# A change to a kernel

A Trainium2 kernel in Tile. Each change is traced through the code before it is run; then its result is given, and at the end why.

## The inputs

From the reference program:

~~~python
D_MODEL = 2048
BATCH = 1
SEQ = 512
DEPTH = 1
N_META = 16
ATTN_WIDTH = D_MODEL // 2
CONV_WIDTH = D_MODEL - ATTN_WIDTH
HEAD_DIM = 128
N_ATTN_HEADS = ATTN_WIDTH // HEAD_DIM
CONV_K = 3
D_FF = -(-(8 * D_MODEL) // (3 * 256)) * 256
Q_BLOCK = 128
IN_COLS = 3 * ATTN_WIDTH + 3 * CONV_WIDTH
EPS = 1e-6
kernel_name = "hymba_stickbreak_shortconv_swiglu"
_drawn_inputs = setup_inputs
def setup_inputs(seed: int = 0) -> dict:
    key = jax.random.key(seed)
    ks = jax.random.split(key, 16)
    f32 = jnp.float32
    def gain(k, shape):
        return 1.0 + 0.02 * jax.random.normal(k, shape, f32)
    return {
        "x": jax.random.normal(ks[0], (BATCH, SEQ, D_MODEL), f32),
        "meta_tokens": jax.random.normal(ks[1], (N_META, D_MODEL), f32),
        "g_mix": gain(ks[2], (DEPTH, D_MODEL)),
        "w_in": jax.random.normal(ks[3], (DEPTH, D_MODEL, IN_COLS), f32) * D_MODEL ** -0.5,
        "g_q": gain(ks[4], (DEPTH, HEAD_DIM)),
        "g_k": gain(ks[5], (DEPTH, HEAD_DIM)),
        "conv_w": jax.random.normal(ks[6], (DEPTH, CONV_K, CONV_WIDTH), f32) * CONV_K ** -0.5,
        "g_attn_out": gain(ks[7], (DEPTH, ATTN_WIDTH)),
        "g_conv_out": gain(ks[8], (DEPTH, CONV_WIDTH)),
        "w_out": jax.random.normal(ks[9], (DEPTH, D_MODEL, D_MODEL), f32) * D_MODEL ** -0.5,
        "g_ffn": gain(ks[10], (DEPTH, D_MODEL)),
        "w_gate": jax.random.normal(ks[11], (DEPTH, D_MODEL, D_FF), f32) * D_MODEL ** -0.5,
        "w_up": jax.random.normal(ks[12], (DEPTH, D_MODEL, D_FF), f32) * D_MODEL ** -0.5,
        "w_down": jax.random.normal(ks[13], (DEPTH, D_FF, D_MODEL), f32) * D_FF ** -0.5,
    }
def setup_inputs(seed=0):
    import zlib
    import numpy as np
    out = dict(_drawn_inputs(seed))
    spreads = {}
    factors = {'g_q': 8.0, 'g_k': 8.0, 'g_attn_out': 5.297, 'g_conv_out': 5.618, 'g_ffn': 5.113}
    for name, (base, spread) in spreads.items():
        noise = np.random.default_rng([zlib.crc32(name.encode()), seed]).standard_normal(out[name].shape)
        drawn = base * np.exp(spread * noise) if base else spread * noise
        out[name] = __import__('jax').numpy.asarray(drawn.astype(out[name].dtype))
    for name, factor in factors.items():
        out[name] = (out[name] * factor).astype(out[name].dtype)
    return out
~~~

## The kernel

This version passes the check below. Parts that the changes do not touch are left out, as marked.

~~~python
import math
from contextlib import ExitStack, nullcontext
import concourse.bass as bass
import concourse.tile as tile
from concourse import mybir
from concourse.masks import make_identity
from concourse._compat import with_exitstack
F32 = mybir.dt.float32
F32R = mybir.dt.float32r
AF = mybir.ActivationFunctionType
ALU = mybir.AluOpType
PSUM = bass.MemoryType.PSUM
P = 128
D = 2048
SEQ = 512
META = 16
L = META + SEQ
HEADS = 8
FF = 5632
KT = D // P
FT = FF // P
CHUNKS = (4, 6, 6, 6)
T2 = SEQ // 2
EPS = 1e-6
Q0 = [0, 112, 240, 368, 496]
@with_exitstack
def hybrid_layer(ctx: ExitStack, tc: tile.TileContext, xT, w_in, w_out, w_gu, w_down, vecs, out):
    nc = tc.nc
    ve, sc, gp, pe = nc.vector, nc.scalar, nc.gpsimd, nc.tensor
    def open_pool(name, bufs=1, **kw):
        return tc.alloc_tile_pool(name=name, bufs=bufs, reuse_waits="tile", **kw)
    keep = ctx.enter_context(tc.tile_pool(name="keep", bufs=1))
    hpool = open_pool("hpool", side="right")
    sw = open_pool("sw", side="right")
    npool = open_pool("npool", side="right")
    rpool = open_pool("rpool", side="right")
    const = open_pool("const", side="right")
    tmp = open_pool("tmp", side="right")
    pp = open_pool("pp", 2, space=PSUM)
    sm = open_pool("sm", 4, space=PSUM)
    n_tmp = [0]
    def t512(cols=SEQ, tag="t", bufs=6):
        n_tmp[0] += 1
        return tmp.tile([P, cols], F32, tag=tag, bufs=bufs, name=f"tmp{n_tmp[0]}")
    def small(name):
        return sm.tile([P, 512], F32, tag="sm", name=name)
    vec = keep.tile([P, 75], F32, name="vec")
    nc.scalar.dma_start(vec, vecs)
    sc.preload_act_table_set("natural_log_exp_and_others")
    g_mix, g_ffn = vec[:, 0:16], vec[:, 16:32]
    g_att, g_cnv = vec[:, 32:40], vec[:, 40:48]
    g_q, g_k = vec[:, 48:49], vec[:, 49:50]
    cw = vec[:, 50:74]
    ones = const.tile([P, P], F32, name="ones")
    ve.memset(ones, 1.0)
    one = const.tile([P, 1], F32, name="one")
    ve.memset(one, 1.0)
    warm = small("warm")
    for i in range(10):
        pe.matmul(warm[:, :P], ones, ones, start=True, stop=True)
    ident = const.tile([P, P], F32, name="ident")
    make_identity(nc, ident)
    later = const.tile([P, P], F32, name="later")
    gp.affine_select(
        out=later, in_=ones, pattern=[[-1, P]], compare_op=ALU.is_gt, fill=0.0, base=0,
        channel_multiplier=1,
    )
    carry = const.tile([P, P], F32R, name="carry")
    ve.tensor_copy(carry, later)
    ve.tensor_copy(carry[0:1, :], ones[0:1, :])
    ones_r = keep.tile([P, P], F32R, name="ones_r")
    ve.tensor_copy(ones_r, ones)
    later_r = const.tile([P, P], F32R, name="later_r")
    ve.tensor_copy(later_r, later)
    gq_s = const.tile([P, 1], F32, name="gq_s")
    ve.tensor_scalar(gq_s, g_q, 1.0 / math.sqrt(P), None, ALU.mult)
    acc_h = hpool.tile([P, SEQ], F32, name="acc_h")
    hpool.tile([P, 24], F32, name="pad_h")
    sw_in = sw.tile([P, 6 * 8 * P], F32, name="sw_in")
    sw_split = sw.tile([P, 6 * 8 * P], F32R, name="sw_split")
    def w_place(t, n, i):
        return t[:, i * n * P : (i + 1) * n * P]
    FIRST = ((0, 2), (2, 4), (4, 8), (8, 12), (12, 16))
    CB = 2
    OUT_TILES = [k + 8 * half for k in range(8) for half in (1, 0)]
    groups_w = [
        [w_in[c, b] for c in (*(c + j for j in range(1, HEADS) for c in (8, 0, 16)), 32, 40, *range(24, 24 + CB)) for b in range(2)],
        [w_out[OUT_TILES[2 * i + t], b] for i in range(KT // 2) for t, b in (((0, 0), (1, 0), (0, 1), (1, 1)) if not i else ((0, 0), (0, 1), (1, 0), (1, 1)))],
    ]
    pairs = []
    for j in range(1, HEADS):
        pairs.append((8, [w_in[c + j, b] for b in range(2) for c in (32, 40)]))
        if j >= CB and j % 2:
            pairs.append((8, [w_in[c, b] for b in range(2) for c in (23 + j, 24 + j)]))
    CONV = len(pairs)
    def gate_up(f):
        return 8, [w_gu[n, f, k] for k in range(2) for n in range(2)]
    def two_down(j, n):
        return 2 * n, [
            w_down[4 * j + m : 4 * j + m + 3 : 2, k, :, : n * P].rearrange("t p c -> p t c") for k in range(2) for m in range(2)
        ]
    for f in range(FT):
        pairs.append(gate_up(f))
    k0 = CHUNKS[0]
    for j in range(KT // 4):
        pairs.append(two_down(j, k0))
    for n in CHUNKS[1:]:
        for j in range(KT // 2):
            pairs.append((n, [w_down[2 * j + m, k][:, k0 * P : (k0 + n) * P] for k in range(2) for m in range(2)]))
        k0 += n
    QUADS = ("11", "12", "22", "21")
    SIX = CONV + FT + KT // 4
    pieces = [("first", a, b) for a, b in FIRST for _ in range(3)]
# ... lines 114 to 119 left out
    S_AHEAD = 2
    READ_FIRST = (*range(CONV + 9, CONV + 13), *range(CONV + FT, SIX))
    latest, opened, cast, put_off, behind = [None], [None], [None], [], []
    def load_first(i):
        _, a, b = pieces[i]
        at = w_place(sw_in, 8, 4 - i % 3 * 2 + a // 8)
        raws.append(at[:, a % 8 * P : (a % 8 + b - a) * P])
        src = w_in[(8, 0, 16)[i % 3], a // 8][:, a % 8 * P : (a % 8 + b - a) * P]
        tc.keep_in_program_order(nc.sync.dma_start(raws[i], src))
    def quad_place(i, q):
        m = QUADS.index(q)
        return w_place(sw_in, pairs[i][0], m if i < SIX else (4 * (i - SIX) + m) % 6)
    def load_quad(i, q):
        if i < len(pairs):
            n, srcs = pairs[i]
            quads[i, q] = quad_place(i, q)
            src, dst = srcs[("11", "12", "21", "22").index(q)], quads[i, q]
            if len(src.shape) == 3:
                dst = dst.rearrange("p (t c) -> p t c", t=2)
            nc.sync.dma_start(dst, src)
    def load_wide(g, i):
        if i < len(groups_w[g]):
            wide[g, i] = w_place(sw_in, 8, i % 4)
            return nc.sync.dma_start(wide[g, i], groups_w[g][i])
        load_quad((0, CONV)[g], QUADS[i % 4])
    def load_next(i, q):
        m = QUADS.index(q)
        if i == CONV - 1:
            load_wide(1, m)
        elif i < SIX:
            load_quad(i + 1, q)
            if i + 1 == SIX and m == 3:
                load_quad(SIX + 1, QUADS[0])
        else:
            load_quad(i + 1 + (m + 2) // 4, QUADS[(m + 2) % 4])
    def split_quad(src, n, half=None, later=False):
        if half is None:
            at = (len(split_w) + 2) % (S_AHEAD + 1) * 16 * P
            hi, lo = (sw_split[:, at + i * n * P : at + (i + 1) * n * P] for i in range(2))
        else:
            at = half * 8 * P
            hi, lo = (sw_split[:, at + i * 4 * P : at + (i * 4 + n) * P] for i in range(2))
        cast[0] = sc.copy(hi, src)
        def low():
            latest[0] = ve.tensor_tensor(lo, src, hi.bitcast(F32), ALU.subtract)
        if not later:
            low()
        split_w.append((hi, lo))
        return low
    def add_quads(i, name, a, b):
        n = pairs[i][0]
        sums[name] = w_place(sw_in, n, (4 if n == 8 else 6) + ((name == "t3") ^ i % 2))
        return ve.tensor_tensor(sums[name], a, b, ALU.add)
    def add_t3(i, b):
        t3 = add_quads(i, "t3", b["12"], b["22"])
        if i == CONV + 1:
            tc.keep_in_program_order(t3)
        load_next(i, "12")
    def add_last(i, b):
        ve.tensor_tensor(sums["t2"], sums["t2"], b["21"], ALU.add)
        load_next(i, "21")
    FIRST_ORDER = (5, 0, 1, 2, 3, 4, 6)
    def read_first(i):
        return tc.issue_after(opened[0].ins) if i in READ_FIRST else nullcontext()
    def prepare():
        kind, i, s = pieces[len(split_w)]
        with tc.high_priority():
# ... lines 187 to 193 left out
            if kind == "wide":
                low = split_quad(wide[i, s], 8, later=True)
                first = behind.pop(0) if behind else None
                with tc.issue_after(first.ins) if first else nullcontext():
# ... lines 198 to 204 left out
            if s == 0:
                if i - 1 in (0, CONV):
                    low = split_quad(b["11"], n, later=True)
                    def rest():
                        low()
                        if i - 1 == CONV:
                            add_quads(i, "t1", b["11"], b["12"])
                        load_next(i, "11")
# ... lines 213 to 220 left out
            elif s == 1:
                with read_first(i - 1):
                    split_quad(sums["t1"], n)
                    sums["t2"] = sums["t1"]
                    latest[0] = ve.tensor_tensor(sums["t2"], sums["t2"], b["22"], ALU.add)
                    if not swapped:
                        add_t3(i, b)
# ... lines 228 to 249 left out
    def next_w():
        ahead = max(min(n_first, used[0] + 6), used[0] + 1 + S_AHEAD)
        if used[0] < n_first:
            ahead = min(ahead, n_first + 1)
        while len(split_w) < min(len(pieces), ahead):
            if n_first < len(split_w) <= n_first + S_AHEAD:
                with tc.issue_after(read_q0[3].ins):
                    prepare()
            else:
                prepare()
        used[0] += 1
        return split_w[used[0] - 1]
    waiting = []
    def after(k_tiles, work):
        waiting.append([k_tiles, work])
    def tick():
        for w in waiting:
            w[0] -= 1
        while any(w[0] <= 0 for w in waiting):
            w = next(w for w in waiting if w[0] <= 0)
            waiting.remove(w)
            w[1]()
    def product_steps(parts, acts, n):
        k, last = 0, n - 1
        while k <= last:
            hi, lo = next_w()
            ws = [(hi[:, a : a + P], lo[:, a : a + P]) for a in range(0, hi.shape[-1], P)]
            for n_part, (ps, a, b) in enumerate(parts):
                for i, (wh, wl) in enumerate(ws):
                    ah, al = acts[k + i]
                    pe.matmul(ps, wh, ah[:, a:b], start=k + i == 0, stop=False)
                    for w, x in ((wl, ah), (wh, al)) if used[0] <= n_first else ((wh, al), (wl, ah)):
                        pe.matmul(ps, w, x[:, a:b], start=False, stop=k + i == last and x is (al if used[0] <= n_first else ah))
                    if (n_part * len(ws) + i + 1) % len(parts) == 0:
                        tick()
            k += len(ws)
            yield
    def product(parts, acts):
        for _ in product_steps(parts, acts, len(acts)):
            pass
    def split(hi, lo, src, eng=ve):
        return sc.copy(hi, src), eng.tensor_tensor(lo, src, hi.bitcast(F32), ALU.subtract)
    def rsqrt(dst, v, n, y=None, t=None, eng=ve, times=None):
        y = t512(n, "r", 3) if y is None else y
        t = t512(n, "r", 3) if t is None else t
        sc.activation(y[:, :n], v, AF.Ln)
        sc.activation(y[:, :n], y[:, :n], AF.Exp, scale=-0.5)
        last = sc.activation(t[:, :n], y[:, :n], AF.Square)
        if times is not None:
            eng.tensor_tensor(y[:, :n], y[:, :n], times, ALU.mult)
        eng.scalar_tensor_tensor(t[:, :n], t[:, :n], -0.5, v, ALU.mult, ALU.mult)
        return last, eng.scalar_tensor_tensor(dst, t[:, :n], 1.5, y[:, :n], ALU.add, ALU.mult)
    def square_sum(acc, src, first, s=None, eng=gp):
        if first:
            sc.activation(acc, src, AF.Square)
        else:
            s = t512(src.shape[-1], "r", 3)[:, : src.shape[-1]] if s is None else s
            sc.activation(s, src, AF.Square)
            eng.tensor_tensor(acc, acc, s, ALU.add)
    dram = ctx.enter_context(tc.tile_pool(name="dram", bufs=1, space=bass.MemoryType.DRAM))
    accp = open_pool("accp")
    xpool = open_pool("xpool", KT, side="right")
    H = L // 2
    n_tiles = [npool.tile([P, 2, L + 48], F32R, name=f"n{k}")[:, :, 4:] for k in range(KT)]
    n_parts = [[t[:, part] for part in range(2)] for t in n_tiles]
    npool.tile([P, 52], F32, name="pad_n")
    n_hl = []
    accs = [rpool.tile([P, L], F32, name=f"acc_x{i}") for i in range(2)]
    acc = accs[0]
    ms, r, eps_r2, r2 = accs[1], rpool.tile([P, L], F32, name="r"), accs[1], acc
    def x_scale():
        ve.tensor_tensor(acc, acc, accs[1], ALU.add)
        for a in (0, H):
            ps = small(f"ssx{a}")
            pe.matmul(ps[:, :H], ones, acc[:, a : a + H], start=True, stop=True)
            ve.tensor_scalar(ms[:, a : a + H], ps[:, :H], 1.0 / D, EPS, ALU.mult, ALU.add)
        rsqrt(r, ms, L)
        gp.tensor_scalar(eps_r2, ms, EPS, 0.0, ALU.mult, ALU.add)
        gp.tensor_tensor(r2, r, r, ALU.mult)
    xts = []
    def load_x(k):
        xts.append(xpool.tile([P, L], F32, tag="xt", name=f"xt{k}"))
        nc.sync.dma_start(xts[k], xT[k])
    def split_x(k):
        nh, nl = (t[:, :L] for t in n_parts[k])
        g = g_mix[:, k : k + 1]
        sc.activation(nh, xts[k], AF.Copy, scale=g)
        ve.scalar_tensor_tensor(nl, xts[k], g, nh.bitcast(F32), ALU.mult, ALU.subtract)
        n_hl.append((nh, nl))
    def square_x(k):
        if k < 2:
            sc.activation(accs[k], xts[k], AF.Square)
        else:
            s = t512(L, "r", 3)
            sc.activation(s, xts[k], AF.Square)
            ve.tensor_tensor(accs[k % 2], accs[k % 2], s, ALU.add)
    def flat(ps):
        return ps.rearrange("p a b -> p (a b)")[:, T2 - META : T2 - META + L]
    def parts_of_all(ps):
        n = T2 + META
        return [(ps[:, 0, T2 - META :], 0, n), (ps[:, 1, :T2], n, L)]
    def two(t):
        return t.rearrange("p (a b) -> p a b", a=2)
    def read_qk(ps, g, cols):
        raw = t512(L, "e", 2)[:, :cols]
        s = t512(L, "e2", 2)[:, :cols]
        sc.activation(s, ps, AF.Square)
        last = sc.activation(raw, ps, AF.Copy, scale=g)
        return raw, s, cols, last
    pk0 = pp.tile([P, 2, 512], F32, tag="pp", name="pk0")
    pq0 = small("pq0")
    pv0 = pp.tile([P, 2, 512], F32, tag="pp", name="pv0")
    steps = [
        product_steps(parts_of_all(pk0), n_hl, KT),
        product_steps([(pq0, META, L)], n_hl, KT),
        product_steps(parts_of_all(pv0), n_hl, KT),
    ]
    for a, b in FIRST:
        if not a:
            load_x(0)
        for i in range(3):
            load_first(len(raws))
        for k in range(max(a, 1), b):
            load_x(k)
    for a, b in FIRST:
        for k in range(a, b):
            split_x(k)
        for step in steps:
            next(step)
    read_k0, read_q0 = read_qk(flat(pk0), g_k, L), read_qk(pq0, gq_s, SEQ)
    for k in range(12):
        square_x(k)
    with tc.issue_after(read_k0[3].ins):
        for k in range(12, KT):
            square_x(k)
    after(1, x_scale)
    xpool.release()
    apool = open_pool("apool", side="right")
    kns = [apool.tile([P, 640], F32, name=f"kn{i}") for i in range(1)]
    for t in kns:
        gp.memset(t[:, L:640], 0.0)
    apool.tile([P, 1344], F32, tag="sp", name="first_sp")
    accp.tile([P, 48], F32, name="pad_acc")
    acc_c = accp.tile([P, SEQ], F32, name="acc_c")
    acc_a = accp.tile([P, SEQ], F32, name="acc_a")
    N = T2 + 2
    C0 = META - 2
    mpool = open_pool("mpool")
    def host(m, name):
        return mpool.tile([P, 8 * N + (48 if m == 0 else 0)], F32R, tag=f"m{m}", name=name)
    hosts = [host(m, f"host{m}") for m in range(2)]
    lent = {}
    for t, row in zip(hosts, ((("kh", 384), ("kl", 384), ("sh", L), ("sl", L)), (("qh", SEQ), ("ql", SEQ), ("bh", 288), ("bl", 288)))):
        at = 0
        for tag, n in row:
            lent[tag] = t[:, at : at + n]
            at += n
    stpool = open_pool("stpool")
    mix_dram = [dram.tile([P, 4, 4, 2 * N], F32R, name=f"mix_dram{m}") for m in range(2)]
    MIX_AT = (1, 2, 0, 3)
    xpool2 = open_pool("xpool2")
    oa_dram = [dram.tile([P, 2, SEQ], F32R, name=f"oa_dram{h}") for h in range(HEADS)]
    def stage(name):
        return stpool.tile([P, 4 * N], F32R, tag="st_o", bufs=2, name=name)
    xs = {}
    def load_mix(k):
        xs[k] = xpool2.tile([P, 4, N], F32, tag="x", name=f"x_mix{k}")
        for m in range(4):
            at = C0 + m % 2 * T2
            tc.keep_in_program_order(nc.sync.dma_start(xs[k][:, m], xT[k + m // 2 * 8][:, at : at + N]))
    def mix_x(k):
        x = xs[k]
        for i in range(2):
            sc.activation(x[:, 2 * i : 2 * i + 2], x[:, 2 * i : 2 * i + 2], AF.Copy, scale=g_mix[:, k + 8 * i : k + 8 * i + 1])
        a0, a1, b0, b1 = (x[:, m] for m in range(4))
        ve.tensor_tensor(b1, b1, a1, ALU.subtract)
        ve.tensor_tensor(a1, a0, a1, ALU.subtract)
        ve.scalar_tensor_tensor(a0, b1, -1.0, a0, ALU.mult, ALU.subtract)
        ve.scalar_tensor_tensor(b0, a0, -1.0, b0, ALU.mult, ALU.subtract)
        for m in (2, 0):
            st = stage(f"st_x{k}_{m}").rearrange("p (a b n) -> p a b n", a=2, b=2)
            split(st[:, :, 0], st[:, :, 1], x[:, m : m + 2])
            gp.dma_start(mix_dram[k // 4][:, 2 - m : 4 - m, k % 4], st.rearrange("p a b n -> p a (b n)"))
    def qk_norm(read, dst, parts_of, name, at=("sh", "sl")):
        raw, s, cols = read[:3]
        sh, sl = (lent[t][:, :cols] for t in at)
        dst = raw if dst is None else dst
        cuts = [(0, cols)] if cols == SEQ else [(0, T2), (T2, L)]
        split(sh, sl, s)
        def finish():
            v = t512(L, "v", 2)[:, :cols]
            for a, b in cuts:
                q = small(f"ss_{name}{a}")[:, : b - a]
                pe.matmul(q, ones_r, sh[:, a:b], start=True, stop=False)
                pe.matmul(q, ones_r, sl[:, a:b], start=False, stop=True)
                ve.scalar_tensor_tensor(
                    v[:, a:b], q, 1.0 / P, eps_r2[:, L - cols + a : L - cols + b], ALU.mult, ALU.add
                )
            t = stpool.tile([P, 4 * N], F32, tag="st_o", bufs=2, name="t0") if name == "q0" else None
            last, _ = rsqrt(dst, v, cols, times=raw, t=t)
            hi, lo, n = parts_of
            if name == "k0":
                split_k0.append(lambda: split(hi, lo, dst[:, :n]))
                return
            if name != "q0":
                split(hi, lo, dst[:, :n])
                return
            with tc.issue_after(last.ins):
                split_k0.pop()()
            split_q0.extend(split(hi, lo, dst[:, :n]))
# ... lines 460 to 463 left out
    SEG = [(0, 512), (512, 912), (912, 1344)]
    def head(h):
        if h:
            pk = pp.tile([P, 2, 512], F32, tag="pp", name=f"pk{h}")
# ... lines 468 to 473 left out
        if h:
            load_mix(h - 1)
            pq = pp.tile([P, 2, 512], F32, tag="pp", name=f"pq{h}")
            product([(pq[:, 0, :], META, L)], n_hl)
        read = read_qk(pq[:, 0, :], gq_s, SEQ) if h else read_q0
        qn, qh, ql = read[0], lent["qh"], lent["ql"]
        after(9 if h else 7, qk_norm(read, None, (qh, ql, SEQ), f"q{h}", ("sh", "sl") if h else ("qh", "ql")))
        pv = pv0
        if h:
            pv = pp.tile([P, 2, 512], F32, tag="pp", name=f"pv{h}")
            product(parts_of_all(pv), n_hl)
        vts = []
        def scale_v():
            vts.append(t512(L, "e", 2) if h else stpool.tile([P, 4 * N], F32, tag="st_o", bufs=2, name="v0"))
            with tc.high_priority(0 if h else 1 << 20):
                ve.tensor_tensor(vts[0][:, :L], flat(pv), r, ALU.mult)
# ... lines 490 to 498 left out
    def turned(h, vt):
# ... lines 500 to 503 left out
        vh = apool.tile([P, 384], F32R, tag="vh", name=f"vh{h}")
        vl = apool.tile([P, 384], F32R, tag="vl", name=f"vl{h}")
        v32 = apool.tile([P, 256], F32, tag="v32", name=f"v32{h}")
        with nullcontext() if h else tc.issue_after(split_q0[1].ins):
            split(vh, vl, ta[:, :384])
            ve.tensor_copy(v32[:16, P:], tb[:16, :P])
            last = ve.tensor_copy(v32[:, :P], ta[:, 384:512])
        if not h:
            behind[0] = last
        return vh, vl, v32
    def attend(h, kn, kh, kl, qn, qh, ql, v):
# ... lines 515 to 526 left out
        lw = apool.tile([P, 1344], F32, tag="lw", name=f"lw{h}")
        sp = apool.tile([P, 1344], F32, tag="sp", name=f"sp{h}")
        lb = apool.tile([P, 1344], F32, tag="lb", name=f"lb{h}")
        def causal(t, s):
            regions = {0: [(0, 112, 16)], 1: [(0, P, 0)], 2: [(0, P, 0), (272, 400, 0), (416, 432, 0)]}
            for a, b, base in regions[s]:
                v = t[:, SEG[s][0] + a : SEG[s][0] + b]
                selected[0] = gp.affine_select(
                    out=v, in_=v, pattern=[[1, b - a]], compare_op=ALU.is_gt, fill=0.0,
                    base=base, channel_multiplier=-1,
                )
        hl, ws = [None] * 3, [None] * 3
        for s in (2, 1, 0):
            a, b = SEG[s]
            z = zs[s][:, : b - a]
            sc.activation(lw[:, a:b], z, AF.Abs)
            sc.activation(lw[:, a:b], lw[:, a:b], AF.Exp, scale=-1.0)
            sc.activation(lw[:, a:b], lw[:, a:b], AF.Ln, bias=one[:, 0:1])
            ve.scalar_tensor_tensor(sp[:, a:b], z, 0.0, lw[:, a:b], ALU.max, ALU.add)
            ve.scalar_tensor_tensor(lb[:, a:b], z, 0.0, lw[:, a:b], ALU.min, ALU.subtract)
            causal(sp, s)
            th = apool.tile([P, b - a], F32R, tag=f"th{s}", name=f"sph{h}_{s}")
            tl = apool.tile([P, b - a], F32R, tag=f"tl{s}", name=f"spl{h}_{s}")
            split(th, tl, sp[:, a:b])
            hl[s] = (th, tl)
            if s == 2:
                late = lw[:, a : a + 288]
                ve.tensor_copy(late[:, :P], sp[:, 1184:1312])
                ve.tensor_tensor(late[:, P:144], sp[:, 1312:1328], sp[:, 1328:1344], ALU.add)
                gp.memset(late[:, 144:272], 0.0)
                ve.tensor_copy(late[:, 272:], sp[:, 1328:1344])
# ... lines 558 to 561 left out
        def sums(s):
# ... lines 563 to 573 left out
            if s:
                n, (a0, b0) = SEQ - Q0[s], SEG[s - 1]
                th, tl = hl[s - 1]
                ve.tensor_tensor(lw[0:1, b0 - n : b0], c[0:1, :n], sp[0:1, a : a + n], ALU.add)
                split(th[0:1, :], tl[0:1, :], lw[0:1, a0:b0])
                after(6, lambda: sums(s - 1))
            ve.tensor_tensor(lb[:, a:b], lb[:, a:b], c[:, : b - a], ALU.subtract)
            sc.activation(lw[:, a:b], lb[:, a:b], AF.Exp)
            causal(lw, s)
            n = (512, 400, 272)[s]
            th = apool.tile([P, b - a], F32R, tag=f"th{s}", name=f"wh{h}_{s}")
            tl = apool.tile([P, b - a], F32R, tag=f"tl{s}", name=f"wl{h}_{s}")
            th, tl, w = th[:, :n], tl[:, :n], lw[:, a : a + n]
            ws[s] = (th, tl)
            if s == 2 and not h:
                sc.copy(th, w)
                after(7, lambda: ve.tensor_tensor(tl, w, th.bitcast(F32), ALU.subtract))
            else:
                split(th, tl, w)
            if s == 0:
                after(11, lambda: mix(ws))
        def mix(ws):
            o = small(f"o{h}")
            for b in range(3):
                kk, q0 = slice(b * P, (b + 1) * P), Q0[b]
                th, tl = ws[b]
                pe.matmul(o[:, q0:], vh[:, kk], th, start=b == 0, stop=False)
                pe.matmul(o[:, q0:], vh[:, kk], tl, start=False, stop=False)
                pe.matmul(o[:, q0:], vl[:, kk], th, start=False, stop=False)
            pe.matmul(o[:, Q0[3] :], v32[:, :P], lw[:, 1184:1328], start=False, stop=False)
            pe.matmul(o[:, Q0[4] :], v32[:16, P:], lw[:16, 1328:1344], start=False, stop=True)
            g = g_att[:, h : h + 1]
            st = stage(f"st_o{h}")[:, : 2 * SEQ].rearrange("p (a b) -> p a b", a=2)
            hi = sc.activation(st[:, 0], o, AF.Copy, scale=g)
            lo = ve.scalar_tensor_tensor(st[:, 1], o, g, st[:, 0].bitcast(F32), ALU.mult, ALU.subtract)
            square_sum(acc_a, o, h == 0, eng=ve)
            gp.dma_start(oa_dram[h], st)
            if h < HEADS - 1:
                with tc.issue_after(hi.ins), tc.issue_after(lo.ins):
                    mix_x(h)
        after(14 if h else 9, lambda: sums(2))
    for h in range(HEADS):
        head(h)
    def token_scale(acc, dst, count, name, work, eng=ve, in_order=False, later=False):
        sh, sl = work[:2]
        with tc.high_priority(1 << 20 if in_order else 0):
            split(sh, sl, acc, eng)
            ps = small(f"ss_{name}")
            first_sum = pe.matmul(ps, ones_r, sh, start=True, stop=False)
            if in_order:
                tc.keep_in_program_order(first_sum)
            pe.matmul(ps, ones_r, sl, start=False, stop=True)
        def rest(v, y, t):
            ve.tensor_scalar(v, ps, 1.0 / count, EPS, ALU.mult, ALU.add)
            return rsqrt(dst, v, SEQ, y, t, eng)
        return rest if later else rest(*work[2:])
    def cu_product(name):
        ps = pp.tile([P, 2, 512], F32, tag="pp", name=name)
        product([(ps[:, t, :N], C0 + t * T2, C0 + t * T2 + N) for t in range(2)], n_hl)
        return ps
    def conv3(y, cu, j):
        sc.activation(y, cu[:, :SEQ], AF.Copy, scale=cw[:, 3 * j : 3 * j + 1])
        for t in (1, 2):
            ve.scalar_tensor_tensor(y, cu[:, t : t + SEQ], cw[:, 3 * j + t : 3 * j + t + 1], y, ALU.mult, ALU.add)
    def gated(p, j, y, gb, s):
        ve.tensor_tensor(p, y, gb, ALU.mult)
        square_sum(acc_c, p, j == 0, s, ve)
        sc.activation(p, p, AF.Copy, scale=g_cnv[:, j : j + 1])
    load_mix(7)
    after(19, lambda: mix_x(7))
    pc = cu_product("pc0")
    cu0 = t512(L, "e", 2)[:, : SEQ + 2]
    ve.tensor_tensor(cu0[:, :T2], pc[:, 0, :T2], r2[:, C0 : C0 + T2], ALU.mult)
    ve.tensor_tensor(cu0[:, T2:], pc[:, 1, :N], r2[:, C0 + T2 :], ALU.mult)
    pu = cu_product("pu0")
    ve.tensor_tensor(cu0[:, :T2], pu[:, 0, :T2], cu0[:, :T2], ALU.mult)
    ve.tensor_tensor(cu0[:, T2:], pu[:, 1, :N], cu0[:, T2:], ALU.mult)
    y0 = t512(L, "e2", 2)[:, :SEQ]
    conv3(y0, cu0, 0)
    pb = small("pb0")
    product([(pb, META, L)], n_hl)
    gb0 = t512(L, "v", 2)[:, :SEQ]
    ve.tensor_tensor(gb0, pb, r[:, META:], ALU.mult)
    assert not waiting
    def mixed_view(t):
        return t[:, : 8 * N].rearrange("p (k a n) -> p k a n", k=4, a=2)
    def load_mixed(t, i, m):
        with tc.high_priority(1 << 20):
            return gp.dma_start(t.rearrange("p k a n -> p k (a n)"), mix_dram[m][:, MIX_AT[i]])
    mixed = [[mixed_view(host(m, f"mixed1_{m}")) for m in range(2)]]
    with tc.issue_after(selected[0].ins):
        for m in range(2):
            load_mixed(mixed[0][m], 0, m)
    apool.release()
    xpool2.release()
    stpool.release()
    ocpool = open_pool("ocpool")
    ocpool.tile([P, 48], F32, name="pad_oc")
    def oc_slot(i, dt, name):
        return ocpool.tile([P, SEQ], dt, tag=f"oc{i}", name=name)
    OC_ORDER = (0, 1, 2, 3, 4, 5, 7, 6)
    ocf = {0: oc_slot(0, F32, "p0")}
    gated(ocf[0], 0, y0, gb0, t512(L, "r", 3)[:, :SEQ])
    tmp.release()
    const.release()
    mixp = open_pool("mixp")
    mixed += [[mixp.tile([P, 4, 2, N], F32R, name=f"mixed{i}_{m}") for m in range(2)] for i in (2, 3)]
    for i in (1, 2):
        for m in range(2):
            load = load_mixed(mixed[i][m], i, m)
            if i > 1 or m:
                tc.keep_in_program_order(load)
    ctmp = open_pool("ctmp", side="right")
    def raw_block(kh, th, a=0, n=N):
        at = C0 + th * T2 + a
        return lambda part, k: n_parts[k + 8 * kh][part][:, at : at + n]
    def mixed_block(t, a=0, n=N):
        return lambda part, k: t[k // 4][:, k % 4, part, a : a + n]
    def last_block(a=0, n=N):
        return lambda part, k: n_parts[k][part][:, C0 + N + a : C0 + N + a + n]
    def conv_acts(a=0, n=N):
        return [
            raw_block(0, 0, a, n),
            *(mixed_block(t, a, n) for t in mixed),
            last_block(a, n),
            raw_block(1, 0, a, n),
            raw_block(1, 1, a, n),
        ]
    CN = SEQ + 2
    gb1 = oc_slot(7, F32, "gb1")
    pb = pp.tile([P, 2, 512], F32, tag="pp", name="pb1")
    product([(pb[:, 0, :], META, L)], n_hl)
    ve.tensor_tensor(gb1, pb[:, 0, :], r[:, META:], ALU.mult)
    sm.release()
    pp.release()
    xyz = open_pool("xyz", 2, space=PSUM)
    sm = open_pool("sm2", 1, space=PSUM)
    for k in range(8):
        tc.keep_in_program_order(gp.dma_start(n_tiles[k][:, :, C0 + N : C0 + 2 * N], mix_dram[k // 4][:, MIX_AT[3], k % 4].rearrange("p (a n) -> p a n", a=2)))
    sides_c = ctmp.tile([P, 3, N], F32, name="sides_c")
    def wide_product(parts, acts):
        hi, lo = next_w()
        for ps, a, b in parts:
            for n, (k, ah, al) in enumerate(acts):
                kk = slice(k * P, (k + 1) * P)
                pe.matmul(ps, hi[:, kk], ah[:, a:b], start=n == 0, stop=False)
                pe.matmul(ps, hi[:, kk], al[:, a:b], start=False, stop=False)
                pe.matmul(ps, lo[:, kk], ah[:, a:b], start=False, stop=n == 7)
                if b == SEQ:
                    tick()
    def block_product(ps, act, start):
        hi, lo = next_w()
        i = pieces[used[0] - 1][1]
        m = max(1, ps.shape[-1] // T2)
        cols = ps.shape[-1] // m
        n = pairs[i][0] // m
        for j in range(m):
            p, skip = ps[:, j * cols : (j + 1) * cols], m > 1 or not start
            for k in range(n):
                kk = slice((j * n + k) * P, (j * n + k + 1) * P)
                ah, al = act(0, k), act(1, k)
                opening = pe.matmul(p, hi[:, kk], ah, start=start and j == k == 0, stop=False, skip_group_check=skip)
                if j == k == 0:
                    tc.keep_in_program_order(opening)
                pe.matmul(p, hi[:, kk], al, start=False, stop=False, skip_group_check=skip)
                pe.matmul(p, lo[:, kk], ah, start=False, stop=k == n - 1, skip_group_check=skip)
    between, side_read = [], [None]
    def go_between():
        if between:
            with tc.high_priority(), tc.issue_after(latest[0].ins):
                between.pop(0)()
    def pair_product(acts, cols, out2, side, fifth=None, hook=None):
        i = pieces[used[0]][1]
        def bank(name):
            return xyz.tile([P, 512], F32, tag=name, name=f"{name}{i}")[:, :cols]
        def read_out(dst, src):
            with tc.high_priority(1 << 20 if i in (CONV, CONV + 1) else 0):
                side_read[0] = sc.copy(dst, src)
        y, z, x = bank("y"), bank("z"), bank("x")
        p1, p5, u2 = side
        first = i in (0, CONV)
        if first:
            block_product(y, acts[5], True)
            go_between()
        block_product(x, acts[0], True)
        read_out(p1, x)
        go_between()
        if hook:
            hook(1)
        block_product(z, acts[1], True)
        go_between()
        read_out(p5, z)
        if hook:
            hook(2)
        block_product(x, acts[2], False)
        read_out(u2, x)
        if hook:
            hook(3)
        block_product(z, acts[3], False)
        ve.scalar_tensor_tensor(out2[0], z, -1.0, u2, ALU.mult, ALU.subtract)
        block_product(x, acts[4], False)
        opened[0] = ve.scalar_tensor_tensor(out2[1], x, -1.0, p5, ALU.mult, ALU.subtract)
        while put_off:
            with tc.high_priority(), tc.issue_after(opened[0].ins):
                put_off.pop()()
        if fifth:
            fifth()
        if not first:
            block_product(y, acts[5], True)
        return y, lambda: (block_product(x, acts[6], False), x)[1]
    def conv_pair(j, fifth=None):
        u = ctmp.tile([P, CN], F32, tag="cu", bufs=2, name=f"cu{j}")
        y, last = pair_product(conv_acts(), N, [u[:, t * T2 : t * T2 + N] for t in range(2)], [sides_c[:, t] for t in range(3)], fifth)
        ve.tensor_tensor(u, u, r2[:, C0:], ALU.mult)
        c = sides_c[:, 0, :T2]
        ve.tensor_tensor(c, y[:, :T2], c, ALU.add)
        ve.tensor_tensor(u[:, :T2], u[:, :T2], c, ALU.mult)
        x = last()
        ve.tensor_tensor(u[:, T2:], x, u[:, T2:], ALU.mult)
        ocf[j] = ctmp.tile([P, SEQ], F32, tag="work0", name="y6") if j == 6 else oc_slot(min(j, 6), F32, f"y{j}")
        conv3(ocf[j], u, j)
    def gate_pair(j):
        b1 = ctmp.tile([P, CN], F32, tag="cu", bufs=2, name=f"b{j}")[:, :SEQ]
        b0 = ctmp.tile([P, CN], F32, name=f"b{j - 1}", tag="b0")[:, :SEQ]
        y, last = pair_product(conv_acts(2, T2), T2, [b1[:, t * T2 : (t + 1) * T2] for t in range(2)], [sides_c[:, t, :T2] for t in range(3)])
        ve.tensor_tensor(b1, b1, r[:, META:], ALU.mult)
        gated(ocf[j], j, ocf[j], b1, b1)
        c = sides_c[:, 0, :T2]
        ve.tensor_tensor(c, y, c, ALU.add)
        ve.tensor_tensor(b0[:, :T2], c, r[:, META : META + T2], ALU.mult)
        x = last()
        ve.tensor_tensor(b0[:, T2:], x, r[:, META + T2 :], ALU.mult)
        gated(ocf[j - 1], j - 1, ocf[j - 1], b0, b0)
    waiting_a = []
    def scale_a():
        w = [ctmp.tile([P, SEQ], F32R, tag=f"work{i}", name=f"acc_{i}") for i in (1, 2)]
        waiting_a.append(token_scale(acc_a, acc_a, 1024, "a", w, ve, True, True))
    def scale_a_rest():
        waiting_a.pop()(*(ctmp.tile([P, SEQ], F32, tag=f"work{i}", name=f"work_a{i}") for i in range(3)))
    for j in range(1, HEADS):
        conv_pair(j, scale_a if j == 1 else None)
        if j == 1:
            gated(ocf[1], 1, ocf[1], gb1, gb1)
        elif j == 2:
            scale_a_rest()
        elif j % 2:
            gate_pair(j)
    def pad(pool, n):
        pool.tile([P, n // 4], F32, name=f"pad_{pool.name}")
    mixp.release()
    oapool = open_pool("oapool")
    oa_at = []
    for m in range(2):
        t = host(m, f"oa{m}")[:, : 4 * SEQ].rearrange("p (h a b) -> p h a b", h=2, a=2)
        oa_at += [t[:, h] for h in range(2)]
    oa_last = oapool.tile([P, 4, 2, SEQ], F32R, name="oa_last")
    oa_at += [oa_last[:, h] for h in range(4)]
    pad(oapool, 128)
    for h in range(HEADS):
        gp.dma_start(oa_at[h], oa_dram[h])
    oc_hi = oapool.tile([P, HEADS, SEQ], F32R, name="oc_hi")
    oc_lo = {}
    for j, i in zip(OC_ORDER, (7, 0, 1, 2, 3, 4, 5, 6)):
        oc_lo[j] = oc_slot(i, F32R, f"oc_lo{j}")
        split(oc_hi[:, j], oc_lo[j], ocf[j])
    ctmp.release()
    rpool.release()
    npool.release()
    oa = [(h, oa_at[h][:, 0], oa_at[h][:, 1]) for h in range(HEADS)]
    oc = [(j, oc_hi[:, j], oc_lo[j]) for j in OC_ORDER]
    fpool = open_pool("fpool", side="right")
    hbuf = open_pool("hbuf", side="right")
    def slots(pool, dt, m, n, name, tail=60, **kw):
        c = 2 * m * n * T2
        t = pool.tile([P, 4 + c + tail], dt, name=name, **kw)
        t = t[:, 4 : 4 + c].rearrange("p (s a k t) -> p s a k t", s=m, a=2, k=n)
        return [t[:, s] for s in range(m)]
    def slot(pool, dt, n, tag, name):
        return slots(pool, dt, 1, n, name, tag=tag)[0]
# ... lines 853 to 856 left out
    fx = {i: dram.tile([P, 2, 8, T2], F32R, name=f"fx{i}") for i in (4, 6)}
    def wide_tmp(tag, dt=F32, bufs=1):
        n_tmp[0] += 1
        return hbuf.tile([P, SEQ], dt, tag=tag, bufs=bufs, name=f"w{n_tmp[0]}")
    def scale_c():
        w = (wide_tmp("st", F32R, 2), wide_tmp("st", F32R, 2), t2, wide_tmp("h", bufs=2), t1)
        token_scale(acc_c, acc_c, 1024, "c", w)
    t1, t2 = (w_place(sw_in, 8, 5)[:, n * SEQ : (n + 1) * SEQ] for n in range(2))
    def load_f(s, n):
        for part in range(2):
            gp.dma_start(acts[s][:, part, :n], fx[s][:, part, :n], max_dma_last_dim=4096)
    ps_out = []
    def out_tile():
        i = len(ps_out)
        ps_out.append([[(xyz.tile([P, 512], F32, tag=t, name=f"po{i}{t}"), 0, SEQ)] for t in ("x", "z")])
        if i == KT - 1:
            z, y = ps_out[i][1][0][0], xyz.tile([P, 512], F32, tag="y", name=f"po{i}y")
            ps_out[i][1] = [(y[:, T2:], T2, SEQ), (z[:, :T2], 0, T2)]
# ... lines 875 to 880 left out
    for i, j in enumerate(OUT_TILES):
        hj = wide_tmp("h", bufs=2)
        gp.dma_start(hj, xT[j][:, META:])
        if 0 < i < KT - 1:
            out_tile()
            for part in range(2):
                wide_product(ps_out[i + 1][part], (oa, oc)[part])
        if i == KT - 2:
            oapool.release()
            ocpool.release()
            mpool.release()
            fp = open_pool("fp")
            pad(fp, 64)
            sides = fp.tile([P, 3 * T2], F32, name="sides")
# ... lines 895 to 898 left out
            def new_places(i):
                p, m = groups[i]
                for n, t in enumerate(slots(rings_p[p], F32R, m, 6, f"ring{i}", tag=f"ring{i}")):
                    ring[i + n] = t
            def ring_place():
                n_ring[0] += 1
                return ring[(n_ring[0] - 1) % 12]
# ... lines 906 to 914 left out
        if half == 1:
            src = hbuf.tile([P, 6, T2], F32, tag="src", name=f"src{k}")
        def residual(eng):
            ve.tensor_tensor(t1, ps[0][0][0], acc_a, ALU.mult)
            eng.tensor_tensor(hj, hj, t1, ALU.add)
            for o, a, b in ps[1]:
                ve.tensor_tensor(t2[:, a:b], o, acc_c[:, a:b], ALU.mult)
                eng.tensor_tensor(hj[:, a:b], hj[:, a:b], t2[:, a:b], ALU.add)
                blks = src[:, 2 * half + a // T2 : 2 * half + b // T2]
                sc.activation(blks, hj[:, a:b].rearrange("p (a t) -> p a t", t=T2), AF.Copy, scale=g_ffn[:, j : j + 1])
                if a:
                    late_block()
        def split_f(s, i):
            split(acts[s][:, 0, k], acts[s][:, 1, k], src[:, i])
        def late_block():
            ve.tensor_tensor(src[:, 4], src[:, 3], src[:, 1], ALU.subtract)
            split_f(1, 4)
        def third_block():
            ve.scalar_tensor_tensor(src[:, 4], src[:, 4], -1.0, src[:, 0], ALU.mult, ALU.subtract)
            split_f(2, 4)
        def fourth_block():
            ve.scalar_tensor_tensor(src[:, 5], src[:, 4], -1.0, src[:, 2], ALU.mult, ALU.subtract)
            if i < KT - 1:
                ve.tensor_tensor(src[:, 1], src[:, 0], src[:, 1], ALU.subtract)
            split_f(3, 5)
        def fifth_block():
            ve.tensor_tensor(src[:, 1], src[:, 0], src[:, 1], ALU.subtract)
            split_f(4, 1)
            square_sum(acc_h, hj, False, wide_tmp("h", bufs=2), ve)
            hbuf.release()
            nonlocal apool
            apool = open_pool("apool")
# ... lines 947 to 971 left out
    def ffn_pair(acts, c1, c2, fifth=None, hook=None):
        cols = c1.shape[-1]
        side = [sides[:, n * T2 : n * T2 + cols] if cols == T2 or not n else c2[:, 2 - n] for n in range(3)]
        views = [lambda part, k, t=t: t[:, part, k] for t in acts]
        y, last = pair_product(views, cols, [c2[:, t] for t in range(2)], side, fifth, hook)
        ve.tensor_tensor(c1[:, 0], y, side[0], ALU.add)
        return last()
    gu_pool = open_pool("gu_pool", 2)
    def h_scale():
        w = apool.tile([P, 5, SEQ], F32R, tag="s5", name="work_r")
        a, b = apool.tile([P, 2, SEQ], F32, tag="odd", name="work_a"), apool.tile([P, SEQ], F32, tag="even", name="work_b")
        rest = token_scale(acc_h, acc_h, D, "h", (w[:, 0], w[:, 1]), ve, True, True)
        waiting_h.append(lambda: rest(a[:, 0], a[:, 1], b))
    waiting_h = []
    def h_scale_rest():
        with tc.issue_after(opened[0].ins):
            last, _ = waiting_h.pop()()
        with tc.issue_after(last.ins):
            sc.preload_act_table_set("silu_and_others")
    r_h = two(acc_h)
    fd = [[dram.tile([P, 2, n, T2], F32R, name=f"fd{c}_{s}") for s in range(7)] for c, n in enumerate(CHUNKS)]
    at = [(c, k) for c, n in enumerate(CHUNKS) for k in range(n)]
    def store_acts(blks, n, slots, kp):
        t = apool.tile([P, 2, n, T2], F32R, tag=f"s{n}", name=f"s{kp}_{n}")
        split(t[:, 0], t[:, 1], blks)
        c, k = at[kp]
        for i, s in enumerate(slots):
            if kp < FT // 2 - 1:
                gp.dma_start(fd[c][s][:, :, k], t[:, :, i])
            else:
                nc.sync.dma_start(fd[c][s][:, :, k].bitcast(F32), t[:, :, i].bitcast(F32))
    even = [None]
    open_gates = []
    AT_ONCE = 3 * CHUNKS[0]
    stores = []
    def gate(f, g1, u1, store_later=False):
        if f < 2 * CHUNKS[0]:
            ve.tensor_tensor(u1, u1, r_h, ALU.mult)
        ve.tensor_tensor(g1, g1, r_h, ALU.mult)
        sc.activation(g1, g1, AF.Silu)
        if f % 2 == 0:
            even[0] = even_f = apool.tile([P, 3, T2], F32, tag="even", name=f"even{f}")
# ... lines 1014 to 1016 left out
        else:
            even_f = even[0]
            odd = apool.tile([P, 5, T2], F32, tag="odd", name=f"odd{f}")
# ... lines 1020 to 1028 left out
    def load_acts(c, s):
        if c < len(CHUNKS):
            n = CHUNKS[c]
            if c:
                rings[c, s] = ring_place()[:, :, :n]
            elif s:
                rings[c, s] = slot(first, F32R, n, f"first{s}", f"first{s}")
            else:
                rings[c, s] = ring[0][:, :, :n]
            for part in range(2):
                gp.dma_start(rings[c, s][:, part], fd[c][s][:, part], max_dma_last_dim=3072)
    for f in range(FT):
        g1 = gu_pool.tile([P, 2, T2], F32, tag="c1", name=f"g{f}")
        u1 = gu_pool.tile([P, 2, T2], F32, tag="c2", name=f"u{f}")
        def hook(n):
            if n == max(AT_ONCE - f, 1) and open_gates:
                with tc.issue_after(latest[0].ins):
                    gate(*open_gates.pop(0), True)
            if n == 3 and stores:
                with tc.issue_after(side_read[0].ins):
                    store_acts(*stores.pop())
        x = ffn_pair(acts, g1, u1, (h_scale, h_scale_rest)[f] if f < 2 else None, hook if f > AT_ONCE - 4 else None)
        sc.copy(g1[:, 1], x)
        open_gates.append((f, g1, u1))
        if f <= AT_ONCE - 4:
# ... lines 1054 to 1065 left out
    d_first = first.tile([P, 4, SEQ], F32, name="d_first")
# ... lines 1067 to 1072 left out
    d = cpool.tile([P, 4, SEQ], F32, name="d")
# ... lines 1074 to 1076 left out
    def add_down(j, c):
        gp.dma_start(two(out[j]), c, accum_op=ALU.add)
    def part(c, n):
        return c[:, :, n * T2 : (n + 1) * T2]
    def down(c1, c2, acts, j, so_far):
        x = ffn_pair(acts, c1, c2)
        ve.tensor_tensor(c2, c2, r_h, ALU.mult)
        if so_far:
            ve.tensor_tensor(c2, c2, so_far[1], ALU.add)
            nc.sync.dma_start(two(out[2 * j + 1]), c2)
        else:
            add_down(2 * j + 1, c2)
        for k, src in enumerate((c1[:, 0], x)):
            ve.tensor_tensor(c1[:, k], src, r_h[:, k], ALU.mult)
            if so_far:
                ve.tensor_tensor(c1[:, k], c1[:, k], so_far[0][:, k], ALU.add)
                nc.sync.dma_start(two(out[2 * j])[:, k], c1[:, k])
        if not so_far:
            add_down(2 * j, c1)
    for j in range(KT // 4):
# ... lines 1097 to 1100 left out
        if j == KT // 4 - 1:
# ... lines 1102 to 1106 left out
            load_acts(1, 6)
        sc.copy(c1[:, 1], x)
        for m, c in ((1, c2), (0, c1)):
            for n in range(2):
# ... lines 1111 to 1136 left out
def kernel(**inputs):
# ... lines 1138 to 1140 left out
    def a(name):
        return np.asarray(inputs[name])
    def tiles(w, rows):
        k, n = w.shape
        t = w.reshape(k // rows, rows // P, P, n // P, P).transpose(3, 0, 2, 1, 4)
        return np.ascontiguousarray(t).reshape(n // P, k // rows, P, rows)
    def cols(v):
        return v.reshape(-1, P).T
# ... lines 1149 to 1173 left out
    args = [nc.dram_tensor(n, v.shape, mybir.dt.from_np(v.dtype), kind="ExternalInput").ap() for n, v in arrays.items()]
    out = nc.dram_tensor("out_T", (KT, P, SEQ), F32, kind="ExternalOutput").ap()
# ... lines 1176 to 1181 left out
~~~

## The check

Each version is built for the chip and then run in the instruction-level simulator with its race detector on. The run must end, and the outputs must be finite and agree with the reference within bounds. A version can fail by a data race, a semaphore race, a deadlock, NaN or inf, wrong values, a read of memory that it has not written, or a refusal by the build. The simulator fills memory that was never written with NaN and refuses most reads of bytes that still belong to an earlier tile. Tile gives a tile its slot at its first write; tiles of one tag take their slots in the order in which the code first writes them, while other ready work may be reordered; a deadlock over slots is found when the kernel is built. The race detector takes semaphore waits and drains, with what follows from them, as order. Queue order serves between TensorE's matmuls and transposes, except in the row-tile case below; on another engine it does not order a compute instruction's write after an earlier compute instruction's read, whatever the distance. It also counts as data races, when nothing orders them, two engines on one PSUM bank and 32-partition quadrant, reads included; two matmuls from different row tiles of one tiling mode into one bank and quadrant; and two Pool instructions in which different Q7 cores both read or both write the same 16 partitions, the cores being counted from each operand's start partition. A wait on an engine's compute instruction covers its earlier compute instructions. Most reads of SBUF or PSUM bytes last written under another tensor's name are refused, padding included.

## Change 1, to the kernel above

~~~diff
--- before.py
+++ after.py
@@ -392,8 +392,8 @@
     accp.tile([P, 48], F32, name="pad_acc")
     acc_c = accp.tile([P, SEQ], F32, name="acc_c")
     acc_a = accp.tile([P, SEQ], F32, name="acc_a")
-    N = T2 + 2
-    C0 = META - 2
+    N = T2 + 4
+    C0 = META - 4
     mpool = open_pool("mpool")
     def host(m, name):
         return mpool.tile([P, 8 * N + (48 if m == 0 else 0)], F32R, tag=f"m{m}", name=name)
@@ -632,9 +632,9 @@
         product([(ps[:, t, :N], C0 + t * T2, C0 + t * T2 + N) for t in range(2)], n_hl)
         return ps
     def conv3(y, cu, j):
-        sc.activation(y, cu[:, :SEQ], AF.Copy, scale=cw[:, 3 * j : 3 * j + 1])
+        sc.activation(y, cu[:, 2 : 2 + SEQ], AF.Copy, scale=cw[:, 3 * j : 3 * j + 1])
         for t in (1, 2):
-            ve.scalar_tensor_tensor(y, cu[:, t : t + SEQ], cw[:, 3 * j + t : 3 * j + t + 1], y, ALU.mult, ALU.add)
+            ve.scalar_tensor_tensor(y, cu[:, 2 + t : 2 + t + SEQ], cw[:, 3 * j + t : 3 * j + t + 1], y, ALU.mult, ALU.add)
     def gated(p, j, y, gb, s):
         ve.tensor_tensor(p, y, gb, ALU.mult)
         square_sum(acc_c, p, j == 0, s, ve)
@@ -642,7 +642,7 @@
     load_mix(7)
     after(19, lambda: mix_x(7))
     pc = cu_product("pc0")
-    cu0 = t512(L, "e", 2)[:, : SEQ + 2]
+    cu0 = t512(L, "e", 2)[:, : SEQ + 4]
     ve.tensor_tensor(cu0[:, :T2], pc[:, 0, :T2], r2[:, C0 : C0 + T2], ALU.mult)
     ve.tensor_tensor(cu0[:, T2:], pc[:, 1, :N], r2[:, C0 + T2 :], ALU.mult)
     pu = cu_product("pu0")
@@ -699,7 +699,7 @@
             raw_block(1, 0, a, n),
             raw_block(1, 1, a, n),
         ]
-    CN = SEQ + 2
+    CN = SEQ + 4
     gb1 = oc_slot(7, F32, "gb1")
     pb = pp.tile([P, 2, 512], F32, tag="pp", name="pb1")
     product([(pb[:, 0, :], META, L)], n_hl)
@@ -795,7 +795,7 @@
     def gate_pair(j):
         b1 = ctmp.tile([P, CN], F32, tag="cu", bufs=2, name=f"b{j}")[:, :SEQ]
         b0 = ctmp.tile([P, CN], F32, name=f"b{j - 1}", tag="b0")[:, :SEQ]
-        y, last = pair_product(conv_acts(2, T2), T2, [b1[:, t * T2 : (t + 1) * T2] for t in range(2)], [sides_c[:, t, :T2] for t in range(3)])
+        y, last = pair_product(conv_acts(4, T2), T2, [b1[:, t * T2 : (t + 1) * T2] for t in range(2)], [sides_c[:, t, :T2] for t in range(3)])
         ve.tensor_tensor(b1, b1, r[:, META:], ALU.mult)
         gated(ocf[j], j, ocf[j], b1, b1)
         c = sides_c[:, 0, :T2]
~~~

### Trace

1. The hunks in order.
- Hunk 1: `N` 258 to 260, `C0` 14 to 12. Touches `host` (tags m0, m1), `mix_dram`, `stage` and `t0`/`v0` (tag st_o), `xs` (tag x), `mixed`, `sides_c`, the PSUM slices `[:, t, :N]` and `bank`, and the views of `n_parts`.
- Hunk 2: `conv3` reads `cu` two columns later.
- Hunk 3: `cu0` view 514 to 516 columns (tag e).
- Hunk 4: `CN` 514 to 516 (tags cu, b0).
- Hunk 5: `gate_pair` uses `conv_acts(4, T2)`.
No instruction is added or removed, and no wait goes away.

2. Token alignment. `C0 + N` is 272 before and after. Half 0 covers token columns 12..272 and half 1 covers 268..528, which ends at L = 528. `load_mix` reads `xT[...][:, at : at + N]` with `at` = 12 or 268, so the end is 528 and in range. Column c of `cu` is token column 12 + c. Output s needs columns 16+s-2, 16+s-1 and 16+s. Tap t reads `cu[:, 2 + t + s]`, which is column 14 + t + s, the same as before (14 + t + s). The largest read is t = 2, `4 : 516`, equal to the width of `cu`. The taps line up.

3. `cu0`. The tile has L = 528 columns and the view 516. `cu0[:, :T2]` takes `pc[:, 0, :256]` times `r2[:, 12:268]`. `cu0[:, T2:]` is 260 wide, `pc[:, 1, :N]` is 260 and `r2[:, 268:]` is 260. `cu_product` writes `ps[:, t, :N]` from `n_hl` columns 12..272 and 268..528, all within the `[:, :L]` written by `split_x`. Each output has 260 fp32 in a 512-column bank, inside the one-bank limit that the Trainium skill's page "PSUM — Partial Sum Buffer" gives. All 516 columns are written before `conv3` reads them.

4. The parked block in `n_tiles`, the tightest place. The tile is `[P, 2, L + 48]` = 576 columns, and the view `[:, :, 4:]` leaves 572. The DMA writes `n_tiles[k][:, :, C0 + N : C0 + 2 * N]`. Before that was 272..530; now it is 272..532. Does it overrun? 532 ≤ 572, so there are 40 columns to spare per part. Does it overwrite something still needed? It goes to k in 0..7 only. `raw_block(0, 0)` reads tiles 0..7 at 12..272, ending exactly where the parked block starts. `raw_block(1, 0)` and `raw_block(1, 1)` read tiles 8..15 at 12..272 and 268..528, and those tiles are not overwritten. `raw_block(0, 1)` is not used. The last full-width product, `pb1`, is traced before the DMA on the same tiles, as a write after read that the framework tracks. `last_block` reads 272..532, precisely the bytes the DMA writes, through views of the same tile. Columns 528..532 are never read before the DMA writes them.

5. `mix_dram` shape. `[P, 4, 4, 2 * N]` scales with N. `st` is `4 * N` = 1040 columns, rearranged with a = 2, b = 2 to n = 260. `mix_x` writes slots `2 - m : 4 - m` at `k % 4` in full for k = 0..7. `load_mixed` and the parked DMA read `2 * N` = 520 per k. Source and destination shapes agree. One row of `mix_dram`, `2 * N` for one slot and one k, is 520 × 4 = 2080 contiguous bytes.

6. `host` and `lent`. `8 * N` = 2080, plus 48 for m = 0. Row 0 lends 384 + 384 + 528 + 528 = 1824 columns. Row 1 lends 512 + 512 + 288 + 288 = 1600. `oa{m}` takes `4 * SEQ` = 2048. All fit. `mixed_view` takes `[:, : 8 * N]` and `load_mixed` fills all of it under the new name `mixed1_m` before the products read it. `stage(...)[:, : 2 * SEQ]` needs 1024 of 1040, and `t0`/`v0` need at most 528.

7. `block_product` with the new width. `m = max(1, ps.shape[-1] // T2)` = 260 // 256 = 1, so `cols` = 260. Each matmul of `conv_pair` moves 260 columns of F32R, an even count; those that read `n_parts` start at element 4 + 12 = 16, 4 + 268 = 272 or 4 + 272 = 276 of the part. The start was 18 and is now 16, still a multiple of the 4-byte element, which is the operand rule in the Trainium skill's page "SBUF — State Buffer". Output stays in one bank per tag x, y, z, and the `start` flags do not move.

8. `conv_pair`. `u` is 516 wide. `out2` = `u[:, 0:260]` and `u[:, 256:516]`, overlapping in four columns instead of two. Both are VectorE writes to one tile, with the dependence tracked. Column 256 + i of half 0 is token 268 + i, which is column i of half 1, so both writes hold the same quantity. `r2[:, C0:]` is 528 − 12 = 516 wide, matching `u`. `u[:, :T2]` is multiplied by `c` (256) and `u[:, T2:]` (260) by `x` (260). For j = 1 through j = 7 the shapes are equal on every trip. `sides_c` `[P, 3, N]` is filled to 260 by `read_out` before use.

9. `gate_pair`. With a = 4, `raw_block` starts at 12 + 4 = 16 = META for half 0 and 272 = META + T2 for half 1, ending at 528. `mixed_block` reads `4 : 260` and `last_block` reads 276..532. These are the same tokens that a = 2 picked under C0 = 14, so `r[:, META:]` still matches.

10. SBUF space. Growth per partition in the attention phase: hosts 2 × 16 × 4 = 128 bytes, st_o 2 × 8 × 4 = 64 bytes, x 8 × 4 = 32 bytes. With 32-byte padding each size moves by whole units: 8256 to 8320, 4128 to 4160. In the conv phase: `mixp` 4 × 64 = 256 bytes, hosts 128 bytes, `sides_c` 3096 to 3120 (padded 3104 to 3136), cu and b0 2056 to 2064 (both pad to 2080). About 420 bytes in all. How close is that to the limit? Attention phase in bytes: keep 832, hpool 2144, sw 49152, npool 16 × 4608 + 224 = 73952, rpool 6336, const 2624, tmp r/e/e2/v 9 × 2112 = 19008, accp 4288, mpool 16832, stpool 8320, xpool2 4160. That gives 187648. apool adds kn 2560, sp/lw/lb 16128, vh/vl/v32 4096, th/tl 10752 = 33536, so the printed total is 221184. This exceeds the roughly 208 KiB that the SBUF page gives after the descriptor scratch, yet the old total was only 224 bytes smaller and builds, so the limit in force is above 220960 and at most 229376; the exact figure is not in the printed lines.

11. Conv phase in bytes: keep 832, hpool 2144, sw 49152, npool 73952, rpool 6336, accp 4288, mpool 16832, ocpool 192 + 8 × 2048 = 16576, mixp 33280, ctmp 3136 + 3 × 2080 + 3 × 2048 = 15520. The total is 218912, below the old attention total of 220960, so this phase fits. After `mixp.release()`, `oapool` 32896 replaces 33280, smaller again. The later FFN phases follow `mpool.release()` and hold no N-sized tile in the printed lines; parts of `head`, `attend` and `turned` are left out. Only the 224 bytes in the attention phase remain open.

12. Shifted addresses. The `pad_*` tiles suggest chosen offsets, and pools after `mpool` move by multiples of 32 bytes. Reuse waits come from `reuse_waits="tile"`, computed from the actual placement, and each resized tile is written before it is read (steps 3 to 9).

13. Weighing. Indices, shapes and taps agree everywhere. The riskiest new access is the read of `n_parts` columns up to 532 by `last_block`, closed by the DMA into `n_tiles[k][:, :, C0 + N : C0 + 2 * N]` within the 572-column view. The one remaining risk is a space refusal from 224 extra bytes, possible but not shown by the printed lines. The forecast is a pass.

Verdict before the run: it passes the check (chance of passing: 77 in 100).

### Result

The version was refused by the build.

~~~text
ValueError: Not enough space for pool "xpool2" with 4.0625 kb per partition, max_allocated=0 in MemoryType.SB. There was 3.90625 kb per partition left
  Pool allocated at kernel.py:31
  line 1177, in kernel: hybrid_layer(tc, *args, out)
~~~

## Trying a fix

The message gives `xpool2` a need of 4.0625 kb, or 4160 bytes per partition, and 3.90625 kb left, or 4000: 160 too few. The need is one `x` tile, 4 × 260 × 4 bytes. Hunk 1's `N = T2 + 4` makes it 32 bytes larger. The same line grows the two hosts by 64 bytes each and the two `st_o` tiles by 32 each, taking 192 bytes from the room. With `N = T2 + 2` the room was 4192 and the need 4128, so only 64 bytes were spare against a growth of 224. A repair can free 160 bytes that live beside `xpool2`. The 48 spare columns of host 0 are 192 bytes; `lent`, `mixed_view` and `oa` all stay inside `8 * N`. Dropping them also leaves the end of `stpool` where it was before the change.

~~~diff
--- before.py
+++ after.py
@@ -397,5 +397,5 @@
     mpool = open_pool("mpool")
     def host(m, name):
-        return mpool.tile([P, 8 * N + (48 if m == 0 else 0)], F32R, tag=f"m{m}", name=name)
+        return mpool.tile([P, 8 * N], F32R, tag=f"m{m}", name=name)
     hosts = [host(m, f"host{m}") for m in range(2)]
     lent = {}
~~~

The room becomes 4192 bytes against a need of 4160, leaving 32. No printed view reads the dropped columns. The convolution phase grows elsewhere but stays smaller than the attention phase, and `fp` starts after `mpool` is released, so its place does not move. The new risk is that `ocpool` and `mixp` overlap earlier tiles differently, changing reuse waits; those follow the actual placement. A fault hidden behind the build refusal is possible but not visible in the indices. Chance of passing: 85 in 100.

The patched version passed the check.

The pass confirms that the space was the fault and that the rest of change 1 holds in the simulator; the patched version was not run on a chip. It cures the fault, writes no new order into the code and keeps all of the change. It gives up only host 0's spare columns, with whatever placement they were meant to give. `pad_n`, 208 bytes padded to 224, would also cover the shortage by arithmetic (not run).

## Why change 1 failed

The rule comes from the build: a pool must fit in the SBUF left beside the pools still open. `xpool2` is the last pool that the printed lines open for the attention phase, so it meets the growth of `mpool` and `stpool` as well as its own. Before the change these lines were protected only by spare space smaller than that growth. The repair frees real space in a pool open at that moment.

On a chip. The build refuses this version, so no program exists and nothing reaches a chip.

The trace in hindsight. Step 10 counted the growth correctly: 128, 64 and 32 bytes. It placed the limit "above 220960 and at most 229376". Step 13 then called the refusal "possible but not shown by the printed lines" and forecast a pass. That assumed the limit lay at least 224 bytes above the old total, and nothing checked it.

The exact limit is not printed. If the printed total of 221184 is complete, the message implies 221024. That is above the roughly 208 KiB of the Trainium skill's page "SBUF — State Buffer", so that sum and the page's figure differ.

The code did show a phase packed tight: `lent` carves attention buffers out of `hosts`, `ms` and `eps_r2` reuse `accs[1]`, and `mix_dram` and `oa_dram` park data in DRAM. Nothing in the change gave space back.

The patched version keeps the indexing of steps 2 to 9 and passes.

To carry over. When a change widens a constant that sizes tiles in several SBUF pools open together, add up the growth and look for space freed in the same phase. If the kernel already lends and aliases buffers there and nothing is freed, rank a space refusal first even at a few hundred bytes.
